# A change to a kernel

A Trainium2 kernel in Tile for eight cores. Each change is traced through the code before it is run; then its result is given, and at the end why.

## The inputs

From the reference program:

~~~python
D_MODEL = 1024
BATCH = 1
SEQ = 4096
DEPTH = 1
D_HYENA = 768
D_LRU = 768
D_MIX = D_HYENA + D_LRU
N_HYENA_GROUPS = 12
N_LRU_HEADS = 12
LRU_HEAD_DIM = D_LRU // N_LRU_HEADS
D_IN = 4 * D_HYENA + 2 * D_LRU
HYENA_SHORT_CONV = 3
LRU_CONV = 4
FILTER_EMB_DIM = 33
FILTER_BANDS = (FILTER_EMB_DIM - 1) // 2
FILTER_HIDDEN = 64
FILTER_TARGET = 1e-2
FAST_DECAY_PCT = 0.3
SLOW_DECAY_PCT = 1.5
MIN_DECAY = math.log(FILTER_TARGET) / FAST_DECAY_PCT
MAX_DECAY = math.log(FILTER_TARGET) / SLOW_DECAY_PCT
LRU_C = 8.0
EPS = 1e-6
kernel_name = "hymba_hyena_rglru_bidir_block"
~~~

The reference program's inputs, by name, type and shape, before any split over the cores:

~~~text
x: bfloat16 [1, 4096, 1024]
norm_g: bfloat16 [1, 1024]
w_in: bfloat16 [1, 1024, 4608]
hy_conv_w: bfloat16 [1, 3, 2304]
hy_conv_b: bfloat16 [1, 2304]
flt_w1: bfloat16 [1, 33, 64]
flt_b1: bfloat16 [1, 64]
flt_f1: bfloat16 [1, 64]
flt_w2: bfloat16 [1, 64, 64]
flt_b2: bfloat16 [1, 64]
flt_f2: bfloat16 [1, 64]
flt_w3: bfloat16 [1, 64, 64]
flt_b3: bfloat16 [1, 64]
flt_f3: bfloat16 [1, 64]
flt_w4: bfloat16 [1, 64, 1536]
hy_skip: bfloat16 [1, 768]
lru_conv_w: bfloat16 [1, 4, 768]
lru_conv_b: bfloat16 [1, 768]
lru_wa: bfloat16 [1, 2, 12, 64, 64]
lru_ba: bfloat16 [1, 2, 768]
lru_wx: bfloat16 [1, 2, 12, 64, 64]
lru_bx: bfloat16 [1, 2, 768]
lru_lam: bfloat16 [1, 2, 768]
hy_out_g: bfloat16 [1, 768]
lru_out_g: bfloat16 [1, 768]
w_out: bfloat16 [1, 1536, 1024]
final_g: bfloat16 [1024]
~~~

## The kernel

This version passes the check below.

~~~python
import math
import numpy as np
import ml_dtypes
from concourse import bass, mybir
from concourse.libnrt import PhysicalAddress
from concourse.replica_groups import get_dma_mask_from_physical, logical_to_physical_core_id
from concourse.kernels.custom_comms.mesh import (
    tile_mesh_allgather_device,
    tile_mesh_alltoall_device,
)
BF = mybir.dt.bfloat16
F32 = mybir.dt.float32
AF = mybir.ActivationFunctionType
ALU = mybir.AluOpType
AX = mybir.AxisListType
RG = [list(range(8))]
EPS = 1e-6
L, D, H = 4096, 1024, 768
MAGIC = 12582912.0
TWO_PI = 2.0 * math.pi
DEBUG = False
def input_shard_spec():
    return {}
def _tables():
    bf = ml_dtypes.bfloat16
    n64 = np.arange(64)
    k1 = np.arange(64)
    a = np.arange(64)
    b = np.arange(64)
    th = 2 * np.pi * (64 * a[:, None, None] + b[None, :, None]) * (k1[None, None, :] - 0.25) / 4096.0
    re, im = np.cos(th), -np.sin(th)
    blk = np.concatenate([re, im, -re], axis=-1)
    f1 = np.concatenate([blk[:, 0::2], blk[:, 1::2]])
    ph = 2 * np.pi * np.outer(n64, n64) / 64.0
    c, s = np.cos(ph), np.sin(ph)
    f2 = np.block([[c, -s], [s, c]])
    m1 = np.block([[c, s], [-s, c]])
    m2 = np.block([[-s, c], [-c, -s]])
    th = 2 * np.pi * (64 * a[None, None, :] + b[None, :, None]) * (k1[:, None, None] - 0.25) / 4096.0
    g1 = np.concatenate([np.cos(th), -np.sin(th)], axis=0) / 4096.0
    eye = np.eye(128)
    t = np.linspace(0.0, 1.0, L, dtype=np.float32)
    w = np.float32(TWO_PI / L) * np.arange(L, dtype=np.float32)
    f = np.linspace(1e-4, 15, 16, dtype=np.float32)
    wf = (w[:, None] * f[None, :]).astype(np.float64)
    z = np.concatenate([t[:, None], np.cos(wf), -np.sin(wf)], axis=1)
    pos = (64 * a[None, :] + b[:, None]).reshape(8, 512)
    zt = np.zeros((8, 128, 512), np.float32)
    for r in range(8):
        zt[r, :33] = z[pos[r]].T
        zt[r, 64:97] = z[(L - pos[r]) % L].T
    mind, maxd = math.log(1e-2) / 0.3, math.log(1e-2) / 1.5
    deltas = np.abs(np.linspace(mind, maxd, H))
    win = np.zeros((8, 128, 2, 32, 96), bf)
    bl = np.repeat(np.arange(2), 64)
    nn = 64 * np.tile(a, 2)[:, None] + bl[:, None] + 2 * np.arange(32)[None, :]
    for r in range(8):
        ch = (128 * np.arange(6)[:, None] + 16 * r + np.arange(16)[None, :]).reshape(-1)
        d = deltas[ch]
        win[r, :, 0] = np.exp(-nn[..., None] / 4095.0 * d)
        wb = np.exp(-(4096 - nn)[..., None] / 4095.0 * d)
        wb[nn == 0] = 0.0
        win[r, :, 1] = wb
    cst = np.zeros((8, 128, 32), np.float32)
    for r in range(8):
        cst[r, :, 0] = 0.0 if r == 0 else 1.0
        cst[r, :, 1] = 0.0 if r == 7 else 1.0
        cst[r, 0, 2] = 0.0 if r == 0 else 1.0
        cst[r, 1:3, 2] = 0.0 if r == 7 else 1.0
        if r >= 1:
            cst[r, :, 8 + r - 1] = 1.0
        if r <= 6:
            cst[r, :, 16 + 6 - r] = 1.0
    sq = np.concatenate([f2, m1, m2, eye], axis=1)
    return dict(
        f1=f1.astype(bf), sq=sq.astype(bf), g1=g1.astype(bf), zt=zt, win=win, cst=cst,
    )
def kernel(tc, ins, outs):
    nc = tc.nc
    V, S, G, T, Y = nc.vector, nc.scalar, nc.gpsimd, nc.tensor, nc.sync
    tab = {k: nc.inline_tensor(v, name="tab_" + k) for k, v in _tables().items()}
    out = outs[0]
    x = ins["x"]
    pid = Y.partition_id()
    pid_g = G.partition_id()
    def dump(name, ap):
        if DEBUG:
            t = nc.dram_tensor("dbg_" + name, list(ap.shape), ap.dtype)
            Y.dma_start(out=t[tuple(slice(None) for _ in ap.shape)], in_=ap)
    from contextlib import ExitStack
    with ExitStack() as es:
        P = es.enter_context(tc.sbuf_pool(name="sb", bufs=1))
        PS = es.enter_context(tc.psum_pool(name="ps", bufs=2))
        es.enter_context(nc.allow_low_precision(reason="bf16 activations"))
        es.enter_context(nc.allow_non_contiguous_dma(reason="parameter layout"))
        def st(shape, dt, tag, bufs=1):
            return P.tile(shape, dt, name=tag, tag=tag, bufs=bufs)
        def pt(shape, dt, tag, bufs=2):
            return PS.tile(shape, dt, name=tag, tag=tag, bufs=bufs)
        def pj(shape=(128, 2, 512), dt=F32):
            return pt(list(shape), dt, "pj", 2)
        def pf(shape, dt=F32):
            return pt(list(shape), dt, "pf", 4)
        def pg(shape, dt=F32):
            return pt(list(shape), dt, "pf", 4)
        with tc.manual_schedule(engines={mybir.EngineType.Activation}):
            xt = st([128, 4, 1024], BF, "a0")
            xr = x[0, bass.ds(pid * 512, 512), :].rearrange("(j p) d -> p j d", p=128)
            for j in range(4):
                Y.dma_start(out=xt[:, j, :], in_=xr[:, j, :])
            xh = st([128, 1024], BF, "x0")
            Y.dma_start(out=xh[0:1, :], in_=x[0, bass.ds((pid * 512 + 4095) % 4096, 1), :])
            Y.dma_start(out=xh[1:3, :], in_=x[0, bass.ds((pid * 512 + 512) % 4096, 2), :])
            cst = st([128, 32], F32, "cst")
            Y.dma_start(out=cst[:], in_=tab["cst"][bass.ds(pid, 1), :, :].rearrange("o p c -> (o p) c"))
            sq = st([128, 512], BF, "sqt")
            Y.dma_start(out=sq[:], in_=tab["sq"][:, :])
            f2, m1, m2, eye = (sq[:, 128 * i:128 * i + 128] for i in range(4))
            w_in = ins["w_in"][0].rearrange("(k p) e -> p k e", p=128)
            wtiles = {}
            def wtile(g, m):
                key = (g, m // 2)
                if key not in wtiles:
                    t = st([128, 8, 256], BF, "win", 3)
                    e0 = 768 * g + 256 * (m // 2)
                    Y.dma_start(out=t[:], in_=w_in[:, :, e0:e0 + 256])
                    wtiles[key] = t
                return wtiles[key][:, :, 128 * (m % 2):128 * (m % 2) + 128]
            wtile(0, 0)
            wtile(2, 0)
            hcur = hcur0 = st([128, 512], F32, "f32s", 3)
            Y.dma_start(out=hcur[:], in_=tab["zt"][bass.ds(pid, 1), :, :].rearrange("o p c -> (o p) c"))
            R = [[("norm_g", 8), ("flt_f1", 1), ("flt_f2", 1), ("flt_f3", 1), ("flt_b1", 1), ("flt_b2", 1), ("flt_b3", 1)],
                 [("hy_conv_w", 54), ("hy_conv_b", 18), ("hy_out_g", 6)],
                 [("lru_conv_w", 24), ("lru_conv_b", 6), ("lru_ba", 12), ("lru_bx", 12), ("lru_lam", 12), ("lru_out_g", 6)]]
            WA = st([128, 4, 6, 128], BF, "WA")
            V.memset(WA[:], 0.0)
            prow = [st([128, 128], BF, "prow%d" % h) for h in range(3)]
            for h in range(3):
                V.memset(prow[h][:], 0.0)
            wsm = st([128, 3, 64], BF, "wsm")
            V.memset(wsm[:], 0.0)
            for h in range(2):
                Y.dma_start(out=wsm[64 * h:64 * h + 33, 0, :], in_=ins["flt_w1"][0])
                Y.dma_start(out=wsm[64 * h:64 * h + 64, 1, :], in_=ins["flt_w2"][0])
                Y.dma_start(out=wsm[64 * h:64 * h + 64, 2, :], in_=ins["flt_w3"][0])
            col = {}
            def load_params(h):
                o = 0
                for nm, n in R[h]:
                    if nm.startswith("flt"):
                        G.dma_start(out=prow[h][o:o + 1, :].rearrange("o (t c) -> o t c", t=2),
                                    in_=ins[nm][0:1, :].unsqueeze(1).to_broadcast([1, 2, 64]))
                    else:
                        v = ins[nm]
                        v = v[:, :].flatten() if len(v.shape) == 2 else v[:, :, :].flatten()
                        G.dma_start(out=prow[h][o:o + n, :], in_=v.rearrange("(r p) -> r p", p=128))
                    col[nm] = 128 * h + o
                    o += n
            load_params(0)
            pc = st([128, 384], F32, "pc")
            def params(h):
                pp = pf([128, 128], BF)
                T.transpose(pp[:], prow[h][:], eye)
                V.tensor_copy(out=pc[:, 128 * h:128 * h + 128], in_=pp[:])
            def pcol(nm, i, n=1):
                return pc[:, col[nm] + i:col[nm] + i + n]
            ssq = st([128, 8], F32, "ssq")
            rst = st([128, 8], F32, "rst")
            mh = st([128, 4], F32, "mh")
            G.memset(mh[:], -0.5)
            V.memset(ssq[:], 1.0)
            def rstd(o, n=1):
                G.tensor_scalar(out=ssq[:, o:o + n], in0=ssq[:, o:o + n], scalar1=1.0 / D, scalar2=EPS, op0=ALU.mult, op1=ALU.add)
                return G.tensor_tensor(out=rst[:, o:o + n], in0=ssq[:, o:o + n], in1=mh[:, 0:1].to_broadcast([128, n]), op=ALU.pow)
            xnT = st([128, 8, 516], BF, "xnT")
            xsa = st([128, 4, 1024], BF, "a1")
            xs = [xsa[:, j, :] for j in range(4)]
            xhs = st([128, 1024], BF, "ur")
            for j in range(4):
                jk = st([128, 1024], BF, "b%d" % (j % 2))
                if j % 2 == 0:
                    S.activation(out=jk[:], in_=xt[:, j, :], func=AF.Square, accum_out=ssq[:, j:j + 1])
                else:
                    V.scalar_tensor_tensor(out=jk[:], in0=xt[:, j, :], scalar=1.0, in1=xt[:, j, :], op0=ALU.mult, op1=ALU.mult,
                                           accum_out=ssq[:, j:j + 1])
            jk = st([128, 1024], BF, "u")
            S.activation(out=jk[0:3, :], in_=xh[0:3, :], func=AF.Square, accum_out=ssq[0:3, 4:5])
            rstd(0, 2)
            last_pow = rstd(2, 3)
            for j in range(4):
                V.tensor_scalar(out=xs[j], in0=xt[:, j, :], scalar1=rst[:, j:j + 1], scalar2=None, op0=ALU.mult)
            V.tensor_tensor(out=rst[0:3, 4:5], in0=rst[0:3, 4:5], in1=cst[0:3, 2:3], op=ALU.mult)
            last_scale = V.tensor_scalar(out=xhs[0:3, :], in0=xh[0:3, :], scalar1=rst[0:3, 4:5], scalar2=None, op0=ALU.mult)
            params(0)
            halo = pf([128, 8, 8], BF)
            for k in range(8):
                pp = pj([128, 512], BF)
                for j in range(4):
                    T.transpose(pp[:, 128 * j:128 * j + 128], xs[j][:, 128 * k:128 * k + 128], eye)
                T.transpose(halo[:, k, 0:3], xhs[0:3, 128 * k:128 * k + 128], eye[0:3, 0:3])
                if k % 2:
                    S.activation(out=xnT[:, k, 1:513], in_=pp[:], func=AF.Copy, scale=pcol("norm_g", k))
                else:
                    V.tensor_scalar(out=xnT[:, k, 1:513], in0=pp[:], scalar1=pcol("norm_g", k), scalar2=None, op0=ALU.mult)
            V.tensor_tensor(out=xnT[:, :, 0:1], in0=halo[:, :, 0:1], in1=pcol("norm_g", 0, 8).unsqueeze(2), op=ALU.mult)
            last_x = V.tensor_tensor(out=xnT[:, :, 513:515], in0=halo[:, :, 1:3], in1=pcol("norm_g", 0, 8).unsqueeze(2).to_broadcast([128, 8, 2]), op=ALU.mult)
            with tc.issue_after(last_pow.ins):
                load_params(1)
                load_params(2)
                win = st([128, 2, 32, 96], BF, "b12", 2)
                G.dma_start(out=win[:], in_=tab["win"][bass.ds(pid_g, 1)].rearrange("o p f b c -> (o p) f b c"))
                f1 = st([128, 32, 192], BF, "f1")
                G.dma_start(out=f1[:], in_=tab["f1"][:, :, :])
                for d in range(2):
                    for i, nm in enumerate(("lru_wa", "lru_wx")):
                        src = ins[nm][0, d].rearrange("(m e) i j -> e i m j", e=2)
                        for e in range(2):
                            G.dma_start(out=WA[64 * e:64 * e + 64, 2 * d + i, :, 64 * e:64 * e + 64], in_=src[e])
                g1 = st([128, 64, 64], BF, "g1")
                last_big = G.dma_start(out=g1[:], in_=tab["g1"][:, :, :])
            dump("xnT", xnT[:, :, 0:515])
            skb = st([128, 1], BF, "skb")
            skv = ins["hy_skip"][0].rearrange("(m q) -> m q", q=128)
            for m in range(6):
                Y.dma_start(out=skb[16 * m:16 * m + 16, :], in_=skv[m, bass.ds(pid * 16, 16)].unsqueeze(1))
            w4 = st([128, 2, 96], BF, "w4")
            w4v = ins["flt_w4"][0].rearrange("j (f m c) -> j f m c", f=2, m=6)
            V.memset(w4[:], 0.0)
            for f in range(2):
                Y.dma_start(out=w4[64 * f:64 * f + 64, f, :].rearrange("p (m q) -> p m q", q=16), in_=w4v[:, f, :, bass.ds(pid * 16, 16)])
            def project(g, m, n):
                w = wtile(g, m)
                ps = pj()
                off = 0 if n > 256 else 1
                for k in range(8):
                    for h in range(2):
                        T.matmul(ps[:, h, 0:n], w[:, k, :], xnT[:, k, 256 * h + off:256 * h + off + n], start=(k == 0), stop=(k == 7))
                return ps
            def v2(t):
                return t.rearrange("p (h c) -> p h c", h=2)
            def perm(t):
                return t.rearrange("p (b a) -> p a b", a=8)
            def nat(t):
                return t.rearrange("p (a b) -> p a b", a=8)
            def front(g, m, n, cw, cb):
                ps = project(g, m, n)
                raw = st([128, 2, 260], BF, "raw", 3)
                S.copy(out=raw[:, :, 0:n], in_=ps[:, :, 0:n])
                t1 = st([128, 512], BF, "bt", 6)
                S.activation(out=v2(t1[:]), in_=ps[:, :, 1:257], func=AF.Identity, scale=cw(1), bias=cb)
                return raw, t1
            def tap(raw, t1, k, w, E=None):
                E = E or V
                t0 = st([128, 512], BF, "bt", 6)
                E.tensor_scalar(out=v2(t0[:]), in0=raw[:, :, k:k + 256], scalar1=w, scalar2=None, op0=ALU.mult)
                E.tensor_tensor(out=t1[:], in0=t1[:], in1=t0[:], op=ALU.add)
            def hyconv(g, m, dst, permuted=True):
                cw = lambda k: pcol("hy_conv_w", 18 * k + 6 * g + m)
                raw, t1 = front(g, m, 258, cw, pcol("hy_conv_b", 6 * g + m))
                tap(raw, t1, 0, cw(0), V if permuted else G)
                if not permuted:
                    V.scalar_tensor_tensor(out=v2(dst), in0=raw[:, :, 2:258], scalar=cw(2), in1=v2(t1[:]), op0=ALU.mult, op1=ALU.add)
                    return
                for h in range(2):
                    q = lambda t: t.rearrange("p (a b) -> p a b", b=64)
                    V.scalar_tensor_tensor(out=perm(dst)[:, 4 * h:4 * h + 4], in0=q(raw[:, h, 2:258]), scalar=cw(2),
                                           in1=q(t1[:, 256 * h:256 * h + 256]), op0=ALU.mult, op1=ALU.add)
            def evac(i, dst, src):
                if i:
                    V.tensor_copy(out=dst, in_=src)
                else:
                    S.copy(out=dst, in_=src)
            def merge(a, b, ratio):
                ta = tb = 0.0
                for c in a:
                    ta += c
                    while b is not None and tb < ratio * ta:
                        d = next(b, None)
                        if d is None:
                            b = None
                        else:
                            tb += d
            def drain(*gs):
                for g in gs:
                    for _ in g:
                        pass
            def chain_by_turns(a, b):
                for c in b:
                    next(a, None)
                    yield c
                yield from a
            def chain(*gs):
                for g in gs:
                    yield from g
            one = st([128, 2], BF, "one")
            V.memset(one[:], 1.0)
            hb = st([128, 512], BF, "bt", 6)
            hc = st([128, 12], F32, "hc")
            def s_mlp():
                hcur = hcur0
                S.activation(out=hc[:], in_=pcol("lru_lam", 0, 12), func=AF.Softplus, scale=-1.0)
                V.tensor_scalar(out=hc[:], in0=hc[:], scalar1=-4.0, scalar2=None, op0=ALU.mult)
                fs = st([128, 6], F32, "fs")
                V.tensor_scalar(out=fs[:, 0:3], in0=pcol("flt_f1", 0, 3), scalar1=1.0 / TWO_PI, scalar2=None, op0=ALU.mult)
                V.tensor_copy(out=fs[:, 3:6], in_=pcol("flt_b1", 0, 3))
                wd = st([128, 3, 2, 64], F32, "wd")
                V.memset(wd[:], 0.0)
                for h in range(2):
                    V.tensor_copy(out=wd[64 * h:64 * h + 64, :, h, :], in_=wsm[64 * h:64 * h + 64])
                for i in range(3):
                    pm = pf([128, 512])
                    T.matmul(pm[:], wd[:, i].rearrange("p h c -> p (h c)"), hcur[:], start=True, stop=True)
                    yield 2.1
                    ta = st([128, 512], F32, "f32s", 3)
                    V.tensor_scalar(out=ta[:], in0=pm[:], scalar1=fs[:, 3 + i:4 + i], scalar2=fs[:, i:i + 1], op0=ALU.add, op1=ALU.mult)
                    tb = st([128, 512], F32, "f32s", 3)
                    V.tensor_scalar(out=tb[:], in0=ta[:], scalar1=MAGIC, scalar2=MAGIC, op0=ALU.add, op1=ALU.subtract)
                    V.tensor_tensor(out=ta[:], in0=ta[:], in1=tb[:], op=ALU.subtract)
                    if i < 2:
                        hcur = st([128, 512], F32, "f32s", 3)
                        S.activation(out=hcur[:], in_=ta[:], func=AF.Sin, scale=TWO_PI * (1.0 - 2e-7))
                    else:
                        S.activation(out=hb[:], in_=ta[:], func=AF.Sin, scale=TWO_PI * (1.0 - 2e-7))
                    yield 2.1
                    yield 2.1
            u = st([128, 6, 512], BF, "u")
            def s_u():
                for m in range(6):
                    vt = st([128, 512], BF, "bt", 6)
                    x1t = st([128, 512], BF, "bt", 6)
                    hyconv(0, m, vt[:])
                    yield 2.1
                    hyconv(2, m, x1t[:])
                    V.tensor_tensor(out=u[:, m, :], in0=vt[:], in1=x1t[:], op=ALU.mult)
                    yield 2.1
            def stage1(y1, terms, ev):
                for b0 in range(0, 32, 4):
                    pq = [pf([128, 4, 128]) for _ in range(2)]
                    for i in range(4):
                        bh = b0 + i
                        ts = terms(bh)
                        for q, (lhs, c0) in enumerate(ts):
                            for l in range(2):
                                T.matmul(pq[l][0:96, i, :], lhs[64 * l:64 * l + 64], f1[64 * l:64 * l + 64, bh, c0:c0 + 128],
                                         start=(q == 0), stop=(q == len(ts) - 1))
                    for l in range(2):
                        dst = y1[0:96].rearrange("p k (r h l) -> p h l r k", r=2, l=2)[:, b0:b0 + 4, l]
                        evac(ev(2 * (b0 // 4) + l), dst, pq[l][0:96].rearrange("p i (r k) -> p i r k", r=2))
                    yield 0.7
            def turn(y1, y2, c0):
                ps = pf([128, 8, 96], BF)
                for i in range(8):
                    T.transpose(ps[:, i, :], y1[0:96, c0 + i, :], eye[0:96, 0:96])
                V.tensor_copy(out=y2[:, c0:c0 + 8, :], in_=ps[:])
            def stage2(y2, dst, c, e):
                yf = y2[:].rearrange("p k c -> p (k c)")
                df = dst[:].rearrange("p k c -> p (k c)")
                ps = pf([128, 512])
                T.matmul(ps[:], f2, yf[:, 512 * c:512 * c + 512], start=True, stop=True)
                evac(e, df[:, 512 * c:512 * c + 512], ps[:])
            nrm = st([128, 2], F32, "nrm")
            skd = st([128, 96], BF, "skd")
            ks = {"w4": w4}
            def s_filter():
                w4 = ks["w4"]
                h3f = ks["h3"][:].rearrange("p b a -> p (b a)")
                kw = st([128, 2, 32, 96], BF, "b12", 2)
                ab = st([128, 64, 96], BF, "krr")
                for b0 in range(0, 32, 5):
                    n = min(5, 32 - b0)
                    for f in range(2):
                        ps = pf([128, 5, 96])
                        for i in range(n):
                            bh = b0 + i
                            T.matmul(ps[:, i, :], h3f[:, 128 * bh:128 * bh + 128], w4[:, f, :], start=True, stop=True)
                        V.tensor_tensor(out=kw[:, f, b0:b0 + n, :], in0=ps[:, 0:n, :], in1=win[:, f, b0:b0 + n, :], op=ALU.mult)
                        yield 0.6
                    S.activation(out=ab[:, 2 * b0:2 * b0 + 2 * n].rearrange("p (f b) c -> p f b c", f=2), in_=kw[:, :, b0:b0 + n, :], func=AF.Abs)
                dump("kw", kw[:])
                ks["ab"] = ab
                ky1 = st([128, 64, 128], BF, "b16")
                yield from stage1(ky1, lambda bh: [(kw[:, 0, bh, :], 0), (kw[:, 1, bh, :], 64)], lambda i: i % 2)
                ky2 = st([128, 64, 96], BF, "b12", 2)
                kk = st([128, 64, 96], BF, "b12", 2)
                yield 2.5
                for q in range(5):
                    if q < 4:
                        for c in range(2):
                            turn(ky1, ky2, 16 * q + 8 * c)
                            yield 0.5
                    if q > 0:
                        for c in range(3):
                            stage2(ky2, kk, 3 * q - 3 + c, c % 2)
                            yield 0.4
                ks["kk"] = kk
            def s_turn_u():
                uR = ks["uR"]
                ut = st([128, 64, 64], BF, "yc")
                d1 = ks["d1"] = st([128, 32, 96], BF, "u")
                for b0 in range(0, 32, 8):
                    V.tensor_copy(out=ut[0:96, 2 * b0:2 * b0 + 16].rearrange("p b (r a) -> p b r a", a=8),
                                  in_=uR[0:96, :, 16 * b0:16 * b0 + 128].rearrange("p r (b a) -> p b r a", a=8))
                    ps = pf([128, 8, 96], BF)
                    for i in range(8):
                        bh = b0 + i
                        T.transpose(ps[:, i, :], ut[0:96, 2 * bh:2 * bh + 2, :].rearrange("p l a -> p (l a)"), eye[0:96, 0:96])
                    V.tensor_copy(out=d1[:, b0:b0 + 8, :], in_=ps[:])
                    yield 0.8
            def s_norm():
                psn = pf([128, 8])
                for i in range(64):
                    T.matmul(psn[0:96, 0:1], ks["ab"][:, i, :], one[:, 0:1], start=(i == 0), stop=(i == 63))
                V.tensor_scalar(out=nrm[0:96, 0:1], in0=psn[0:96, 0:1], scalar1=EPS, scalar2=None, op0=ALU.add)
                V.reciprocal(out=nrm[0:96, 1:2], in_=nrm[0:96, 0:1])
                skf = st([128, 1], F32, "skf")
                V.tensor_copy(out=skf[0:96, :], in_=skb[0:96, :])
                V.tensor_scalar(out=skd[0:96, :], in0=eye[0:96, 0:96], scalar1=skf[0:96, 0:1], scalar2=nrm[0:96, 0:1], op0=ALU.mult, op1=ALU.mult)
                krr = st([128, 64, 96], BF, "krr")
                kii = st([128, 64, 96], BF, "kii")
                kk = ks["kk"]
                Y.dma_start(out=krr[0:64], in_=kk[0:64])
                Y.dma_start(out=krr[64:128], in_=kk[0:64])
                Y.dma_start(out=kii[0:64], in_=kk[64:128])
                Y.dma_start(out=kii[64:128], in_=kk[64:128])
                dump("kk", kk[:])
                ks["krr"], ks["kii"] = krr, kii
                yield 1.6
            def s_conv():
                krr, kii, uR = ks["krr"], ks["kii"], ks["uR"]
                d1 = ks["d1"]
                uy1 = st([128, 64, 128], BF, "b16")
                yield from stage1(uy1, lambda bh: [(d1[:, bh, :], 0)], lambda i: i % 4 == 3)
                uy2 = st([128, 64, 96], BF, "b12", 2)
                ux = st([128, 64, 96], BF, "b12", 2)
                z1 = st([128, 64, 128], BF, "f1")
                yield 2.5
                for q in range(6):
                    if q < 4:
                        for c in range(2):
                            turn(uy1, uy2, 16 * q + 8 * c)
                            yield 0.5
                    if 1 <= q < 5:
                        for c in range(3):
                            stage2(uy2, ux, 3 * q - 3 + c, c == 2)
                            yield 0.4
                    if q >= 2:
                        for c0 in range(16 * q - 32, 16 * q - 16, 4):
                            ps = pf([128, 4, 128])
                            for i in range(4):
                                T.matmul(ps[0:96, i, :], krr[:, c0 + i, :], m1, start=True, stop=False)
                                T.matmul(ps[0:96, i, :], kii[:, c0 + i, :], m2, start=False, stop=True)
                            evac(c0 // 4 % 2, z1[0:96].rearrange("p b (r k) -> p k r b", r=2)[:, c0:c0 + 4],
                                 ps[0:96].rearrange("p i (r b) -> p i r b", r=2))
                            yield 0.6
                    if 1 <= q < 5:
                        sl = slice(16 * q - 16, 16 * q)
                        V.tensor_tensor(out=krr[:, sl], in0=krr[:, sl], in1=ux[:, sl], op=ALU.mult)
                        V.tensor_tensor(out=kii[:, sl], in0=kii[:, sl], in1=ux[:, sl], op=ALU.mult)
                        yield 0.5
                yield 2.5
                dump("ux", ux[:])
                load_wo()
                z2 = st([128, 64, 96], BF, "b12", 2)
                yR = st([128, 8, 512], BF, "b16")
                yv = yR[0:96].rearrange("p r (a b) -> p b r a", a=8)
                uv = uR[0:96].rearrange("p r (b a) -> p b r a", a=8)
                for b0 in range(0, 80, 8):
                    if b0 < 64:
                        turn(z1, z2, b0)
                        yield 0.5
                    if b0 >= 32:
                        k = b0 // 8 - 4
                        if k % 2:
                            G.tensor_scalar(out=wo[1][:, k, :], in0=wo[1][:, k, :], scalar1=pcol("lru_out_g", k), scalar2=None, op0=ALU.mult)
                        else:
                            S.activation(out=wo[1][:, k, :], in_=wo[1][:, k, :], func=AF.Copy, scale=pcol("lru_out_g", k))
                        V.tensor_scalar(out=wo[0][:, k, :], in0=wo[0][:, k, :], scalar1=pcol("hy_out_g", k), scalar2=None, op0=ALU.mult)
                    if b0 > 8:
                        c0 = b0 - 16
                        ps = pf([128, 8, 64])
                        T.matmul(ps[0:96].rearrange("p b (r a) -> p b r a", a=8), skd[0:96, :], uv[:, c0:c0 + 8], start=True, stop=False, skip_group_check=True)
                        for i in range(8):
                            T.matmul(ps[0:96, i, :], z2[:, c0 + i, :], g1[:, c0 + i, :], start=False, stop=(i == 7), skip_group_check=True)
                        src = ps[0:96].rearrange("p b (r a) -> p b r a", a=8)
                        if c0 % 32 == 24:
                            V.tensor_scalar(out=yv[:, c0:c0 + 8], in0=src, scalar1=nrm[0:96, 1:2], scalar2=None, op0=ALU.mult)
                        else:
                            S.activation(out=yv[:, c0:c0 + 8], in_=src, func=AF.Copy, scale=nrm[0:96, 1:2])
                        yield 0.5
                dump("yR", yR[0:96])
                ks["yR"] = yR
            hba = st([128, 24], F32, "hba")
            av = [st([128, 6, 512], F32, "a%d" % d) for d in range(2)]
            bv = [st([128, 6, 512], BF, "b%d" % d) for d in range(2)]
            acc = st([128, 12], F32, "acc")
            pk = st([128, 24], F32, "pk")
            def s_gates():
                V.tensor_scalar(out=hba[:], in0=pc[:, col["lru_ba"]:col["lru_ba"] + 24], scalar1=0.5, scalar2=None, op0=ALU.mult)
                xbs = {}
                for mm in range(8):
                    if mm < 6:
                        m = mm
                        cw = lambda k: pcol("lru_conv_w", 6 * k + m)
                        raw, t1 = front(4, m, 259, cw, pcol("lru_conv_b", m))
                        tap(raw, t1, 0, cw(0))
                        tap(raw, t1, 2, cw(2))
                        xb = st([128, 512], BF, "xb", 3)
                        V.scalar_tensor_tensor(out=v2(xb[:]), in0=raw[:, :, 3:259], scalar=cw(3), in1=v2(t1[:]), op0=ALU.mult, op1=ALU.add)
                        xbs[m] = xb
                        yield 2.1
                    if mm > 1:
                        m = mm - 2
                        xb = xbs[m]
                        for d in range(2):
                            q = 6 * d + m
                            pr = pf([128, 512])
                            T.matmul(pr[:], WA[:, 2 * d, m, :], xb[:], start=True, stop=True)
                            px = pf([128, 512])
                            T.matmul(px[:], WA[:, 2 * d + 1, m, :], xb[:], start=True, stop=True)
                            S.activation(out=av[d][:, m, :], in_=pr[:], func=AF.Tanh, scale=0.5, bias=hba[:, q:q + 1], accum_out=acc[:, q:q + 1])
                            ti = st([128, 512], BF, "bt", 6)
                            S.activation(out=ti[:], in_=px[:], func=AF.Tanh, scale=0.5, bias=hba[:, 12 + q:13 + q])
                            V.scalar_tensor_tensor(out=bv[d][:, m, :], in0=ti[:], scalar=1.0, in1=xb[:], op0=ALU.add, op1=ALU.mult)
                            yield 1.9
                V.scalar_tensor_tensor(out=acc[:], in0=acc[:], scalar=512.0, in1=hc[:], op0=ALU.add, op1=ALU.mult)
            def s_decay():
                S.activation(out=pk[:, 0:12], in_=acc[:], func=AF.Exp)
                for m in range(6):
                    for d in range(2):
                        q = 6 * d + m
                        S.activation(out=av[d][:, m, :], in_=av[d][:, m, :], func=AF.Exp, scale=hc[:, q:q + 1], bias=hc[:, q:q + 1])
                        E = G if d == 0 else V
                        E.tensor_scalar(out=av[d][:, m, :], in0=av[d][:, m, :], scalar1=1.0, scalar2=None, op0=ALU.min)
                        e = 0 if d == 0 else 511
                        E.tensor_scalar(out=av[d][:, m, e:e + 1], in0=av[d][:, m, e:e + 1], scalar1=cst[:, d:d + 1], scalar2=None, op0=ALU.mult)
                        yield 0.6
            x0 = st([128, 6, 512], BF, "x0")
            def rev(d):
                return (lambda t: t) if d == 0 else (lambda t: t[:, ::-1])
            def s_scan1():
                todo = [(d, m) for m in range(6) for d in range(2)]
                for i in range(14):
                    if i < 12:
                        d, m = todo[i]
                        a2 = st([128, 512], F32, "f32s", 3)
                        S.activation(out=a2[:], in_=av[d][:, m, :], func=AF.Square)
                        mu = st([128, 512], BF, "bt", 6)
                        S.activation(out=mu[:], in_=a2[:], func=AF.Sqrt, scale=-0.25, bias=0.25)
                        G.tensor_tensor(out=bv[d][:, m, :], in0=bv[d][:, m, :], in1=mu[:], op=ALU.mult)
                    if i >= 2:
                        d, m = todo[i - 2]
                        q = 6 * d + m
                        r = rev(d)
                        hs = st([128, 512], F32, "f32s", 3)
                        V.tensor_tensor_scan(out=r(hs[:]), data0=r(av[d][:, m, :]), data1=r(bv[d][:, m, :]), initial=0.0, op0=ALU.mult, op1=ALU.add)
                        e = 511 if d == 0 else 0
                        V.tensor_copy(out=pk[:, 12 + q:13 + q], in_=hs[:, e:e + 1])
                    yield 1.2
                dump("pk", pk[:])
            def s_x0():
                for m in range(6):
                    hyconv(1, m, x0[:, m, :], permuted=False)
                    yield 2.1
            pka = st([128, 8, 24], F32, "pka")
            cin = st([128, 2, 6], F32, "cin")
            def s_silu(g):
                if "yc" not in ks:
                    ks["yc"] = st([128, 12, 512], BF, "yc")
                yc = ks["yc"]
                o = 6 if g == 5 else 0
                for m in range(6):
                    ps = project(g, m, 256)
                    S.activation(out=v2(yc[:, o + m, :]), in_=ps[:, :, 0:256], func=AF.Silu)
                    yield 2.1
            def s_carry():
                ca = st([128, 2, 6, 8], F32, "f32s", 3)
                ch = st([128, 2, 6, 8], F32, "f32s", 3)
                pkv = pka[:].rearrange("p r (k d m) -> p k d m r", k=2, d=2)
                for k, t in ((0, ca), (1, ch)):
                    V.tensor_copy(out=t[:, 0], in_=pkv[:, k, 0])
                    V.tensor_copy(out=t[:, 1], in_=pkv[:, k, 1][:, :, ::-1])
                V.memset(ca[:, :, :, 0:1], 0.0)
                fl = lambda t: t[:].rearrange("p d m r -> p (d m r)")
                V.tensor_tensor_scan(out=fl(ca), data0=fl(ca), data1=fl(ch), initial=0.0, op0=ALU.mult, op1=ALU.add)
                for d in range(2):
                    V.tensor_tensor(out=ca[:, d], in0=ca[:, d], in1=cst[:, 8 + 8 * d:16 + 8 * d].unsqueeze(1).to_broadcast([128, 6, 8]), op=ALU.mult)
                V.tensor_reduce(out=cin[:], in_=ca[:], axis=AX.X, op=ALU.add)
                yield 1.0
            def s_scan2():
                yc = ks["yc"]
                for m in range(6):
                    for d in range(2):
                        r = rev(d)
                        V.tensor_tensor_scan(out=r(bv[d][:, m, :]), data0=r(av[d][:, m, :]), data1=r(bv[d][:, m, :]), initial=cin[:, d, m:m + 1], op0=ALU.mult, op1=ALU.add)
                    hl = st([128, 512], BF, "bt", 6)
                    G.tensor_tensor(out=hl[:], in0=bv[0][:, m, :], in1=bv[1][:, m, :], op=ALU.add)
                    S.activation(out=bv[1][:, m, :], in_=hl[:], func=AF.Square)
                    G.tensor_tensor(out=yc[:, 6 + m, :], in0=yc[:, 6 + m, :], in1=hl[:], op=ALU.mult)
                    yield 2.2
            def s_hyena(h):
                yb, yc = ks["yb"], ks["yc"]
                sl = slice(256 * h, 256 * h + 256)
                for m in range(6):
                    V.tensor_tensor(out=x0[:, m, sl], in0=x0[:, m, sl], in1=yb[:, m, sl], op=ALU.mult)
                    V.tensor_tensor(out=yc[:, m, sl], in0=x0[:, m, sl], in1=yc[:, m, sl], op=ALU.mult)
                    S.activation(out=sqy[:, m, sl], in_=x0[:, m, sl], func=AF.Square)
                sumsq(0, sqy, 2 * h, 2)
            wov = ins["w_out"][0].rearrange("(k p) d -> p k d", p=128)
            fv = lambda p_: p_[:].rearrange("p h c -> p (h c)")
            rr = [st([128, 4], F32, "rr%d" % o) for o in range(2)]
            z = []
            def sumsq(o, src, j0, n):
                pss = pf([128, 8])
                for j in range(j0, j0 + n):
                    for m in range(6):
                        T.matmul(pss[:, j:j + 1], src[:, m, 128 * j:128 * j + 128], one[:, 0:1], start=(m == 0), stop=(m == 5))
                S.activation(out=rr[o][:, j0:j0 + n], in_=pss[:, j0:j0 + n], func=AF.Sqrt, scale=1.0 / H, bias=eps[:, 0:1])
                V.reciprocal(out=rr[o][:, j0:j0 + n], in_=rr[o][:, j0:j0 + n])
            def mm(o, j, ps):
                yc = ks["yc"]
                for k in range(6):
                    for h in range(2):
                        T.matmul(ps[h], yc[:, 6 * o + k, 128 * j:128 * j + 128], wo[o][:, k, 512 * h:512 * h + 512], start=(k == 0), stop=(k == 5))
            def half(o, j, add):
                if o:
                    ps = [pf([128, 512])[:] for _ in range(2)]
                else:
                    t = pj()
                    ps = [t[:, h, :] for h in range(2)]
                mm(o, j, ps)
                for h in range(2):
                    q = slice(512 * h, 512 * h + 512)
                    V.scalar_tensor_tensor(out=z[j][:, q], in0=ps[h], scalar=rr[o][:, j:j + 1], in1=add[:, q], op0=ALU.mult, op1=ALU.add)
            def load_w(o, tag):
                t = st([128, 6, 1024], BF, tag)
                for k in range(6):
                    Y.dma_start(out=t[:, k, :], in_=wov[:, 6 * o + k, :])
                return t
            wo = []
            def load_wo():
                wo.append(load_w(0, "kii"))
                wo.append(load_w(1, "krr"))
            def s_params():
                params(1)
                params(2)
                yield 0.1
            drain(s_params())
            drain(chain_by_turns(s_mlp(), s_u()))
            dump("u", u[:])
            ks["h3"] = st([128, 64, 64], BF, "kii")
            tile_mesh_allgather_device(
                tc, ks["h3"][:].rearrange("p (r b) a -> p r (b a)", r=8), hb[:], "R p f -> S p R f", replica_groups=RG)
            dump("h3", ks["h3"][:])
            ks["uR"] = st([128, 8, 512], BF, "ur")
            tile_mesh_alltoall_device(tc, ks["uR"][0:96], u[:], "R (S q) m t -> S (m q) R t", {"S": 8, "q": 16, "m": 6}, replica_groups=RG)
            def s_gather():
                tile_mesh_allgather_device(tc, pka[:], pk[:], "R p f -> S p R f", replica_groups=RG)
                yield 0.0
            def mix(a, b, n=1):
                i = 0
                for c in a:
                    yield c
                    i += 1
                    if i % n == 0:
                        d = next(b, None)
                        if d is not None:
                            yield d
                yield from b
            fill = chain(s_gates(), s_decay(), mix(s_scan1(), s_x0(), 2), s_gather(), s_silu(5), s_carry(), mix(s_scan2(), s_silu(3)))
            drain(s_turn_u())
            merge(s_filter(), fill, 1.0)
            merge(s_norm(), fill, 1.0)
            merge(s_conv(), fill, 1.2)
            ks["yb"] = st([128, 6, 512], BF, "ur")
            tile_mesh_alltoall_device(tc, ks["yb"][:], ks["yR"][0:96], "R (m q) S t -> S (R q) m t", {"S": 8, "q": 16, "m": 6}, replica_groups=RG)
            fg = st([128, 1024], BF, "WA")
            Y.dma_start(out=fg[:], in_=ins["final_g"][:].unsqueeze(0).to_broadcast([128, 1024]))
            xt = st([128, 4, 1024], BF, "f1")
            for j in range(4):
                Y.dma_start(out=xt[:, j, :], in_=xr[:, j, :])
            eps = st([128, 1], F32, "eps")
            V.memset(eps[:], EPS)
            drain(fill)
            zt = [st([128, 2, 1024], F32, "a%d" % i) for i in range(2)]
            z = [zt[j // 2][:, j % 2, :] for j in range(4)]
            sqy = st([128, 6, 512], BF, "u")
            ot = st([128, 4, 1024], BF, "xnT")
            s2 = st([128, 8], F32, "s2")
            s_hyena(0)
            s_hyena(1)
            sumsq(1, bv[1], 0, 4)
            for j in range(4):
                half(1, j, xt[:, j, :])
                half(0, j, z[j])
                jk = st([128, 1024], BF, "b%d" % (j % 2))
                S.activation(out=jk[:], in_=z[j], func=AF.Square, accum_out=s2[:, j:j + 1])
                S.activation(out=s2[:, j:j + 1], in_=s2[:, j:j + 1], func=AF.Sqrt, scale=1.0 / D, bias=eps[:, 0:1])
                V.reciprocal(out=s2[:, 4 + j:5 + j], in_=s2[:, j:j + 1])
                V.scalar_tensor_tensor(out=ot[:, j, :], in0=z[j], scalar=s2[:, 4 + j:5 + j], in1=fg[:], op0=ALU.mult, op1=ALU.mult)
            dump("yhy", x0[:])
        place = [[("b16", 8, 0, 7)], [("b12", 6, 0, 6), ("win", 2, 6, 7)], [("b12", 6, 0, 6), ("win", 2, 6, 7)],
                 [("g1", 4, 0, 4), ("win", 2, 4, 6), ("x0", 2, 6, 7)]]
        nb = {"b12": 2, "win": 3}
        land = []
        for j in range(4):
            land.append([(st([128, n, 1024], BF, t, nb.get(t, 1)), a, b) for t, n, a, b in place[j]])
        def rows(r0, r1, j):
            return out[0].rearrange("(r j p) d -> j p r d", j=4, p=128)[j][:, r0:r1]
        with tc.collective(replica_groups=RG, shared_outs=[t[:] for l in land for t, _, _ in l], sems=4,
                           alternate_barrier_sems=True) as cc:
            for arm in tc.SwitchCoreId([mybir.EngineType.Pool], n=128):
                rank = arm.logical % 8
                root = PhysicalAddress.from_phys(logical_to_physical_core_id(arm.logical - rank, 0))
                if rank == 0:
                    cc.wait_entry_barrier(synchronizes=[t[:] for l in land for t, _, _ in l])
                    for j in range(4):
                        inc = sum(get_dma_mask_from_physical(logical_to_physical_core_id(arm.logical + q, 0), root.phys).bit_count()
                                  for q in range(1, 8))
                        cc.wait_inc(cc.sems[j], inc, acquire=[t[:] for t, _, _ in land[j]])
                        for t, a, b in land[j]:
                            last = G.dma_start(out=rows(1 + a, 1 + b, j), in_=t[:, 0:b - a, :])
                        with tc.issue_after(last.ins):
                            G.dma_start(out=rows(0, 1, j), in_=ot[:, j, :])
                else:
                    mask = get_dma_mask_from_physical(arm.pa.phys, root.phys)
                    for j in range(4):
                        for t, a, b in land[j]:
                            if a <= rank - 1 < b:
                                cc.remote_dma(t[:, rank - 1 - a, :], ot[:, j, :], remote_sem=cc.sems[j], pid=root.pnc,
                                              routing_id=root.rid, dma_engine_mask=mask)
~~~

## The check

Each version is built for the chip and then run in the instruction-level simulator with its race detector on. The run must end, and the outputs must be finite and agree with the reference within bounds. A version can fail by a data race, a semaphore race, a deadlock, NaN or inf, wrong values, a read of memory that it has not written, or a refusal by the build. The simulator fills memory that was never written with NaN and refuses most reads of bytes that still belong to an earlier tile. Tile gives a tile its slot at its first write; tiles of one tag take their slots in the order in which the code first writes them, while other ready work may be reordered; a deadlock over slots is found when the kernel is built.

## Change 1, to the kernel above

~~~diff
--- before.py
+++ after.py
@@ -376,9 +376,13 @@
                             T.matmul(ps[:, i, :], h3f[:, 128 * bh:128 * bh + 128], w4[:, f, :], start=True, stop=True)
                         V.tensor_tensor(out=kw[:, f, b0:b0 + n, :], in0=ps[:, 0:n, :], in1=win[:, f, b0:b0 + n, :], op=ALU.mult)
                         yield 0.6
-                    S.activation(out=ab[:, 2 * b0:2 * b0 + 2 * n].rearrange("p (f b) c -> p f b c", f=2), in_=kw[:, :, b0:b0 + n, :], func=AF.Abs)
+                    for f in range(2):
+                        G.tensor_scalar(out=ab[:, 2 * b0 + f * n:2 * b0 + f * n + n].rearrange("p b c -> p (b c)").bitcast(mybir.dt.uint16),
+                                        in0=kw[:, f, b0:b0 + n, :].rearrange("p b c -> p (b c)").bitcast(mybir.dt.uint16),
+                                        scalar1=0x7fff, scalar2=None, op0=ALU.bitwise_and)
                 dump("kw", kw[:])
                 ks["ab"] = ab
+                yield from s_turn_u()
                 ky1 = st([128, 64, 128], BF, "b16")
                 yield from stage1(ky1, lambda bh: [(kw[:, 0, bh, :], 0), (kw[:, 1, bh, :], 64)], lambda i: i % 2)
                 ky2 = st([128, 64, 96], BF, "b12", 2)
@@ -668,7 +672,6 @@
                             yield d
                 yield from b
             fill = chain(s_gates(), s_decay(), mix(s_scan1(), s_x0(), 2), s_gather(), s_silu(5), s_carry(), mix(s_scan2(), s_silu(3)))
-            drain(s_turn_u())
             merge(s_filter(), fill, 1.0)
             merge(s_norm(), fill, 1.0)
             merge(s_conv(), fill, 1.2)
@@ -687,10 +690,12 @@
             sqy = st([128, 6, 512], BF, "u")
             ot = st([128, 4, 1024], BF, "xnT")
             s2 = st([128, 8], F32, "s2")
+            S.activation(out=s2[:, 0:1], in_=eps[:], func=AF.Sqrt)
             s_hyena(0)
-            s_hyena(1)
             sumsq(1, bv[1], 0, 4)
             for j in range(4):
+                if j == 1:
+                    s_hyena(1)
                 half(1, j, xt[:, j, :])
                 half(0, j, z[j])
                 jk = st([128, 1024], BF, "b%d" % (j % 2))
~~~

### Trace

1. The diff, hunk by hunk.
 - Hunk 1: the ScalarE `AF.Abs` from `kw` (tag "b12") to `ab` (tag "krr") becomes two GpSimd `bitwise_and` instructions per block, on uint16 views.
 - Hunk 1, second part: `yield from s_turn_u()` enters `s_filter`. It touches `ut` (tag "yc"), `d1` (tag "u") and PSUM tag "pf".
 - Hunk 2: `drain(s_turn_u())` goes.
 - Hunk 3: a `Sqrt` from `eps` to `s2[:, 0:1]` is added, and `s_hyena(1)` moves into the j loop at j == 1.

2. Does the abs cover the same bytes? The old view of `ab[:, 2*b0:2*b0+2*n]` split as (f b). The new slice starts at `2*b0 + f*n` and has length n. For b0=0, n=5: 0..4 and 5..9. For b0=15: 30..34 and 35..39. For b0=30, n=2: 60..61 and 62..63. All 64 rows are written. Each flattened slice is contiguous, with 480 or 192 elements on both sides. Clearing bit 15 of a bf16 is its absolute value, so `s_norm` sums the same numbers.

3. Is the operand legal for GpSimd? Both `kw` and `ab` are SBUF tiles, so the PSUM ban is not met. There is one tensor input; bf16 and uint16 have equal size, so alignment holds. The Trainium skill's vector pages describe raw-bit mode for VectorE, under which a uint16 stream is masked exactly; for GpSimd the skill does not say whether `bitwise_and` on 16-bit data is accepted. The mask 0x7fff is exact in fp32 as well. The printed lines show no refusal, but this remains a residual risk.

4. Is the read of `kw` ordered after its writer on VectorE? The write `V.tensor_tensor(out=kw[:, f, b0:b0 + n, :]...)` for both f precedes the GpSimd pair in code. Tile tracks the tile accesses and makes the semaphores; the bitcast keeps the tile. The `s_norm` matmuls reading `ks["ab"]` gain a dependency on GpSimd in the same manner. Across Q7 cores, each instruction reads the partitions it writes, and its input comes from VectorE.

5. Could slots of "b12" (two) lock? The first writes run win, kw, ky2, kk. `ky2` needs `win` free, after the last multiply; `kk` needs `kw` free, after `stage1` and the last GpSimd abs. Neither waits on something later. "krr" goes from `ab` to `krr`, whose DMA follows the norm matmuls in code.

6. Does the moved `s_turn_u` still come first on tag "yc"? `ut` must be written before `ks["yc"]` of `s_silu(5)`. The seven blocks yield 14 × 0.6 = 8.4 before `s_turn_u`, and its four trips add 3.2. With ratio 1.0 the fill has spent about 12, while `s_gates` alone lasts 6×2.1 + 12×1.9 = 35.4. So `s_silu` is far off and `ut` comes first.

7. Who supplies `uR`, and who needs `d1`? `ks["uR"]` is set by the all-to-all before `merge(s_filter(), ...)`. The "u" slot passes from `u` to `d1` once the exchange has read it. `ks["d1"]` is set before `s_conv` starts, because the first merge runs `s_filter` to its end; `sqy` takes "u" only later. Each `ps` of tag "pf" is consumed by a VectorE copy inside its own trip.

8. Is the added `Sqrt` safe? `V.memset(eps[:], EPS)` writes [128,1] earlier, and the output is also [128,1]. It is finite, and j=0 overwrites `s2[:, 0:1]` with its accumulated square before reading it.

9. Does j=0 need anything from `s_hyena(1)`? `half(0, 0)` reads `yc[:, k, 0:128]`, and `rr[0][:, 0:1]`. `s_hyena(0)` writes columns 0..255 and `rr[0][:, 0:2]`. At j=1 the second half arrives before j=2 reads 256..383 and `rr[0][:, 2:3]`. `half(1, j)` uses rows 6..11 and `rr[1]`, filled by `sumsq(1, bv[1], 0, 4)`.

10. Do slots hold in that tail? At j=0 `jk` takes "b0" after the last reads in `s_scan2`. At j=1 it takes "b1", after `sumsq(1, ...)` has read `bv[1]`. ScalarE's fixed order places j=0's Square and Sqrt before `s_hyena(1)`'s; those need only `z[0]`, which does not depend on the second half. In `sumsq(0, sqy, 2, 2)` columns 2 and 3 are written one complete group after another and only `2:4` is read, so a later start's cleared bits harm no open sum.

11. Weighing: no missing writer, inverted tag order or circular wait was found. The riskiest new access is the uint16 GpSimd mask; its values, coverage and ordering close at `ab[:, 2 * b0 + f * n:2 * b0 + f * n + n]`, leaving only acceptance of the operation. The forecast is a pass.

Verdict before the run: it passes the check (chance of passing: 80 in 100).

### Result

The version was refused by the build.

~~~text
AssertionError: tensor_scalar on nc.gpsimd: op0=bitwise_and and op1=bypass must each be one of bypass, add, subtract, mult, max, min, is_equal, is_gt, is_ge, is_le, is_lt, the Pool engine's TENSOR_SCALAR op set (neuron-cc: NCC_IXCG966 "Instruction engine check failed (Pool)"; a bit-vector op pair is a Vector-engine-only form there, NCC_IBIR766). not_equal and the bit-vector ops run on nc.vector.tensor_scalar; divide, pow, mod and abs_max on neither engine's tensor_scalar
~~~

## Trying a fix

The message rejects op0=bitwise_and on nc.gpsimd: the Pool engine's TENSOR_SCALAR set holds arithmetic and comparisons, while bit-vector ops belong to nc.vector. The line set off is the added G.tensor_scalar in s_filter, with scalar1=0x7fff; op1=bypass is itself in the set. Trace steps 3 and 11 left this acceptance open, so correct coverage and ordering could not help. No other printed Pool tensor_scalar uses an op outside the set; the pow in rstd is a tensor_tensor. A repair has to form the absolute value from accepted Pool ops. Moving the mask to VectorE would also answer the message, but would abandon the change's choice of Pool. With t = min(x, 0) * -2, t + x is x for x >= 0 and -2x + x = -x below zero. The factor two and the final sum are exact in bf16.

~~~diff
--- before.py
+++ after.py
@@ -378,7 +378,7 @@
                         yield 0.6
                     for f in range(2):
-                        G.tensor_scalar(out=ab[:, 2 * b0 + f * n:2 * b0 + f * n + n].rearrange("p b c -> p (b c)").bitcast(mybir.dt.uint16),
-                                        in0=kw[:, f, b0:b0 + n, :].rearrange("p b c -> p (b c)").bitcast(mybir.dt.uint16),
-                                        scalar1=0x7fff, scalar2=None, op0=ALU.bitwise_and)
+                        av_abs = ab[:, 2 * b0 + f * n:2 * b0 + f * n + n, :]
+                        G.tensor_scalar(out=av_abs, in0=kw[:, f, b0:b0 + n, :], scalar1=0.0, scalar2=-2.0, op0=ALU.min, op1=ALU.mult)
+                        G.tensor_tensor(out=av_abs, in0=av_abs, in1=kw[:, f, b0:b0 + n, :], op=ALU.add)
                 dump("kw", kw[:])
                 ks["ab"] = ab
~~~

The pair uses min and mult, both named in the accepted set, and an in-place bf16 tensor_tensor add on SBUF, close to forms that the kernel already runs on Pool. Tile orders the add after the first write, and both precede the norm matmuls. No tile or slot is added; Pool gains 28 instructions over the 14 it was to run. The remaining risk is a fault that the refusal hid, in the moved s_turn_u or s_hyena(1), where trace steps 5 to 10 hold. Chance of passing: 88 in 100.

The patched version passed the check.

The run confirms that the build accepts `ALU.min` with `ALU.mult` and the add on `G`, and that the outputs agree with the reference; the patched version was not run on a chip. The patch cures the fault for the check. It gives up the one-instruction raw-bit mask. "Pool gains 28 instructions over the 14" is wrong: 28 in all, 14 more. The moved `s_turn_u` and `s_hyena(1)` were not tested alone.

## Why change 1 failed

Which ops an elementwise instruction may use depends on the engine that runs it. That rule comes from the build's message. It concerns the engine, the kind of instruction (here a tensor_scalar) and the op, so no order of events, shape or slot enters. Before the change these lines were safe because `AF.Abs` ran on ScalarE and no bit-vector op was issued on `G`.

On a chip. The build refuses this version, so no program exists and nothing reaches a chip.

The trace in hindsight. Step 3 reached the right line and asked the right question, whether `bitwise_and` is accepted on `G`. It then left the answer as "a residual risk", and step 11 forecast a pass. The raw-bit mode it cited is VectorE's and was no evidence for GpSimd. The printed code gave a warning but no proof: every `G.tensor_scalar` in the passing kernel uses `mult`, `add` or `min`, and none a bitwise op. The exact op list was printed only in the message.

The counts in step 6 hold. 8.4 and 3.2 make 11.6 by the end of `s_turn_u`, which "about 12" rounds, and the total for `s_gates`, 6×2.1 + 12×1.9 = 35.4, is right. Steps 2 and 4 to 10 do not bear on the refusal, and the patched version keeps the moved `s_turn_u`.

To carry over. When an elementwise op moves to a GpSimd tensor_scalar, check the op itself against that engine's TENSOR_SCALAR set, not just memory, dtype and alignment: by the message, bit-vector ops there belong to VectorE alone.
